# A change to a kernel

A Trainium2 kernel in raw Bass. Each change is traced through the code before it is run; then its result is given, and at the end why.

## The inputs

From the reference program:

~~~python
D_MODEL = 2048
BATCH = 1
SEQ = 512
DEPTH = 2
DEC_BATCH = 8
DEC_SEQ = 1
PAST_LEN = 4096
PAGE_SIZE = 128
HEAD_DIM = 128
H_HG = 4
H_ML = 6
H_RT = 6
W_HG = H_HG * HEAD_DIM
W_ML = H_ML * HEAD_DIM
W_RT = H_RT * HEAD_DIM
D_MIX = W_HG + W_ML + W_RT
CONV_W = 4
HG_CHUNK = 16
CHUNK = 64
ROPE_BASE = 10000.0
EPS = 1e-6
COL_SIZES = (W_HG, W_HG, W_HG,
             W_ML, W_ML, W_ML, H_ML, H_ML,
             W_RT, W_RT, W_RT,
             D_MIX)
N_IN = sum(COL_SIZES)
kernel_name = 'hymba_hgrn2_mlstm_retnet_step'
_drawn_inputs = setup_inputs
def setup_inputs(seed: int = 0) -> dict:
    key = jax.random.key(seed)
    ks = jax.random.split(key, 24)
    def nrm(k, shape, s):
        return s * jax.random.normal(k, shape, dtype=jnp.float32)
    return {
        'x_prompt': nrm(ks[0], (BATCH, SEQ, D_MODEL), 1.0),
        'x_sample': nrm(ks[1], (DEC_BATCH, DEC_SEQ, D_MODEL), 1.0),
        'state_hgrn': nrm(ks[2], (DEPTH, DEC_BATCH, H_HG, HEAD_DIM, HEAD_DIM), 0.5),
        'state_mlstm_C': nrm(ks[3], (DEPTH, DEC_BATCH, H_ML, HEAD_DIM, HEAD_DIM), 0.5),
        'state_mlstm_n': nrm(ks[4], (DEPTH, DEC_BATCH, H_ML, HEAD_DIM), 0.5),
        'state_mlstm_m': nrm(ks[5], (DEPTH, DEC_BATCH, H_ML), 1.0),
        'state_mlstm_conv': nrm(ks[6], (DEPTH, DEC_BATCH, CONV_W - 1, 2 * W_ML), 1.0),
        'state_ret': nrm(ks[7], (DEPTH, DEC_BATCH, H_RT, HEAD_DIM, HEAD_DIM), 0.5),
        'c_prompt': nrm(ks[8], (BATCH, D_MODEL), 1.0),
        'c_sample': nrm(ks[9], (DEC_BATCH, D_MODEL), 1.0),
        'g_norm': 1.0 + nrm(ks[10], (DEPTH, D_MODEL), 0.02),
        'w_ada': nrm(ks[11], (DEPTH, D_MODEL, 3 * D_MODEL), 0.5 * D_MODEL ** -0.5),
        'b_ada': nrm(ks[12], (DEPTH, 3 * D_MODEL), 0.02),
        'w_in': nrm(ks[13], (DEPTH, D_MODEL, N_IN), D_MODEL ** -0.5),
        'hgrn_lb': nrm(ks[14], (DEPTH, W_HG), 1.0),
        'mlstm_conv_w': nrm(ks[15], (DEPTH, CONV_W, 2 * W_ML), CONV_W ** -0.5),
        'mlstm_conv_b': nrm(ks[16], (DEPTH, 2 * W_ML), 0.02),
        'mlstm_b_i': nrm(ks[17], (DEPTH, H_ML), 0.1),
        'mlstm_b_f': jnp.linspace(3.0, 6.0, H_ML, dtype=jnp.float32)[None, :] + nrm(ks[18], (DEPTH, H_ML), 0.1),
        'mlstm_skip': 1.0 + nrm(ks[19], (DEPTH, W_ML), 0.02),
        'w_gn': 1.0 + nrm(ks[20], (DEPTH, D_MIX), 0.02),
        'w_out': nrm(ks[21], (DEPTH, D_MIX, D_MODEL), D_MIX ** -0.5),
        'g_final': 1.0 + nrm(ks[22], (D_MODEL,), 0.02),
    }
def setup_inputs(seed=0):
    import zlib
    import numpy as np
    out = dict(_drawn_inputs(seed))
    spreads = {}
    factors = {'mlstm_skip': 8.0, 'w_gn': 8.0, 'g_final': 2.826}
    for name, (base, spread) in spreads.items():
        noise = np.random.default_rng([zlib.crc32(name.encode()), seed]).standard_normal(out[name].shape)
        drawn = base * np.exp(spread * noise) if base else spread * noise
        out[name] = __import__('jax').numpy.asarray(drawn.astype(out[name].dtype))
    for name, factor in factors.items():
        out[name] = (out[name] * factor).astype(out[name].dtype)
    return out
~~~

## The kernel

This version passes the check below. Parts that the changes do not touch are left out, as marked.

~~~python
from contextlib import ExitStack
import numpy as np
import concourse.bass as bass
from concourse import mybir
F32 = mybir.dt.float32
F32R = mybir.dt.float32r
U8 = mybir.dt.uint8
ALU = mybir.AluOpType
ACT = mybir.ActivationFunctionType
P = 128
DEPTH, D, T, NS, HD = 2, 2048, 512, 8, 128
KB = D // P
TOK = T + NS
HALF = TOK // 2
# ... lines 15 to 26 left out
PAD = CONV_W - 1
# ... lines 28 to 30 left out
LEVELS = 7
ADA_N = 512
ADA_GROUPS = 2 * D // ADA_N
ADA_K = 2
ADA_PIECES = KB // ADA_K
ADA_SLOTS = 5
# ... lines 37 to 43 stand in the diff
LOW_FIRST = 4
TILES = 4 * NH + KB
R_GN, R_SKIP, R_CW = 0, NH, NH + H_ML
# ... lines 47 to 53 left out
C_ONE = C_SUM + 9
# ... lines 55 to 69 left out
def constants():
# ... lines 71 to 75 left out
    lm = np.zeros((128, LEVELS * 128), f)
    for v in range(LEVELS):
# ... lines 78 to 102 left out
def program(nc, x_prompt, x_sample, st_hg, st_c, st_n, st_m, st_conv, st_rt, c_prompt, c_sample, g_norm,
# ... lines 104 to 106 left out
    with ExitStack() as ctx:
        def sb(name, *shape, dt=F32):
            return ctx.enter_context(nc.sbuf_tensor(name, list(shape), dt))
        def sem(name):
            return ctx.enter_context(nc.semaphore(name))
        pj = ctx.enter_context(nc.psum_tensor("pj", [P, 4, 512], F32))
        mx = ctx.enter_context(nc.psum_tensor("mx", [P, 4, 512], F32))
        cst = sb("cst", P, N_CST)
        lmask = sb("lmask", P, LEVELS * 128, dt=U8)
        with nc.sbuf_tensor("rows", [P, 2 * KB * TOK], F32) as rows_t:
            pass
        hh = sb("hh", P, KB, TOK, dt=F32R)
# ... lines 119 to 126 stand in the diff
        x0, x1 = xv[:, 0:PAD + TOK], xv[:, PAD + TOK:2 * (PAD + TOK)]
        v, q, k = (xv[:, 2 * PAD + m * TOK:2 * PAD + (m + 1) * TOK] for m in (2, 3, 4))
        t1, t2, t3, t4 = (sb(n, P, TOK) for n in ("t1", "t2", "t3", "t4"))
        with nc.sbuf_tensor("whi_third", [P, LEVELS * T], F32R) as third_t:
            pass
        whi_third = third_t[:, T * 2 + 384:T * 2 + 384 + KB * P]
        lev = sb("lev", P, LEVELS, T)
        qd, dt = sb("qd", P, T), sb("dt", P, T)
        z, zw = sb("z", P, TOK), sb("zw", P, TOK)
        a = t1[:, 0:T].rearrange("p (c t) -> p c t", c=NC)
        kt = t2[:, 0:T].rearrange("p (c t) -> p c t", c=NC)
# ... lines 138 to 140 left out
        with nc.sbuf_tensor("wlo_third", [P, KB * P], F32R) as wlo_third:
            pass
# ... lines 143 to 147 left out
        levf = lev[:].rearrange("p a b -> p (a b)")
        q_pairs = levf[:, 0:2 * HD]
        rope_t = levf[:, 2 * HD:2 * HD + 2 * TOK]
        iw = levf[:, 2 * HD + 2 * TOK:2 * HD + 2 * TOK + T]
        with nc.sbuf_tensor("spare_piece", [P, D], F32) as spare_t:
            pass
# ... lines 154 to 167 left out
        gate_a = levf[:, LEVELS * T - 512:LEVELS * T]
# ... lines 169 to 189 left out
        def y_tile(n):
            return (x0, x1)[n][:, 0:TOK] if n < 2 else (t1, t2, t3, t4)[n % 4][:]
        ident = cst[:, C_ID:C_ID + 128]
        ones = cst[:, C_ONE:C_ONE + 128]
        pair = cst[0:GR, C_PAIR:C_PAIR + 2]
        ssum = cst[:, C_SUM:C_SUM + 9]
# ... lines 196 to 202 stand in the diff
        gate_used, gate_added, gate_tr, gate_ready = sem("gate_used"), sem("gate_added"), sem("gate_tr"), sem("gate_ready")
        ada_used = sem("ada_used")
        adb_in = [sem(f"adb_in{j}") for j in range(ADA_SLOTS)]
        raw_in = [sem(f"raw_in{j}") for j in range(2)]
        hi_done, lo_done = sem("hi_done"), sem("lo_done")
# ... lines 208 to 213 left out
        xt_ready, xt_taken = sem("xt_ready"), sem("xt_taken")
        silu_log, silu_sig, silu_exp = sem("silu_log"), sem("silu_sig"), sem("silu_exp")
        sct_made, sct_ready, sct_taken = sem("sct_made"), sem("sct_ready"), sem("sct_taken")
        init_done, lb_diff, lb_ln = sem("init_done"), sem("lb_diff"), sem("lb_ln")
        lb_log, lb_exp = sem("lb_log"), sem("lb_exp")
        prm_tr, prm_taken = sem("prm_tr"), sem("prm_taken")
# ... lines 220 to 225 stand in the diff
        head_done = sem("head_done")
        ps = {n: sem("p_" + n) for n in ("score", "tr", "u", "o", "back", "cback",
# ... lines 228 to 237 left out
        fin_act, fin_dve = sem("fin_act"), sem("fin_dve")
        half_done = sem("half_done")
# ... lines 240 to 250 stand in the diff
        FIN_BANKS = (mx[:, 0], mx[:, 1], pj[:, 0], pj[:, 1], mx[:, 2], pj[:, 2], pj[:, 3])
        def fin_place(i):
            return i % 5 if i < FIN_EARLY else (i - FIN_EARLY + 5) % 7
# ... lines 254 to 262 left out
        def scorec(l, h, x):
            per = [LEVELS + 1 if k == "hg" else 1 for k in KINDS]
            return l * sum(per) + sum(per[:h]) + x
        def fold(m):
            if m == 0:
                return t3[:, 0:T]
            if m == LEVELS:
# ... lines 270 to 273 left out
        def ada_slot(piece):
            s = piece % ADA_SLOTS
            first = 2 * ADA_N * s if s < 3 else (2 * (PAD + TOK) if s == 3 else 0)
            at = (levf if s < 3 else xv)[:, first:first + 2 * ADA_N]
            return at.rearrange("p (k n) -> p k n", k=ADA_K)
        def ada_quarter(piece_pair):
# ... lines 280 to 292 stand in the diff
            return 3 * (h - FIRST_ML) + x
        def head_of(l, h):
            kind = KINDS[h]
            i = KINDS[:h].count(kind)
# ... lines 297 to 311 left out
        def _(e):
            def load(t, par, src):
                e.wait_ge(lo_done, t - 1)
                for b in range(2):
                    e.dma_start(raw[:, 2 * par + b, :].rearrange("p (k n) -> p k n", k=KB // 2),
                                src[:, b * KB // 2:(b + 1) * KB // 2, :]).then_inc(raw_in[par], 16)
            def params(l):
                for r0, r1, src in (
                        (R_GN, R_SKIP, w_gn[l].rearrange("(r d) -> r d", d=HD)),
                        (R_SKIP, R_CW, skip[l].rearrange("(r d) -> r d", d=HD)),
                        (R_CW, R_CB, conv_w[l].rearrange("j (r d) -> (j r) d", d=HD)),
                        (R_CB, R_NORM, conv_b[l].rearrange("(r d) -> r d", d=HD)),
                        (R_NORM, R_LB, g_norm[l].rearrange("(r d) -> r d", d=HD)),
                        (R_LB, N_PRM, hgrn_lb.rearrange("l (r d) -> (l r) d", d=HD))):
                    e.dma_start(prow[r0:r1, :], src).then_inc(prm_in, 16)
                e.dma_start(brow[0:3 * KB, :], b_ada[l].rearrange("(r d) -> r d", d=HD)).then_inc(prm_in, 16)
                e.dma_start(brow[3 * KB:N_BIAS, :], g_final.rearrange("(r d) -> r d", d=HD)).then_inc(prm_in, 16)
            def first_tiles(l, tiles=(0, 1)):
                for j in tiles:
                    col = COLS[KINDS[0]][j]
                    for b in range(2):
                        e.dma_start(raw[:, 2 * j + b, :].rearrange("p (k n) -> p k n", k=KB // 2),
                                    w_in[l].rearrange("(k p) n -> p k n", p=P)[:, b * KB // 2:(b + 1) * KB // 2, col:col + HD]
                                    ).then_inc(raw_in[j], 16)
            def first_piece(p):
                at = piece_at[piece_slot[p]]
# ... lines 338 to 345 stand in the diff
                src = w_ada[0].rearrange("(k p) n -> p k n", p=P)[:, ks * i:ks * (i + 1), c0:c0 + count * P]
                e.dma_start(at.rearrange("p (k n) -> p k n", k=ks), src).then_inc(piece_in[piece_slot[p]], 16)
            e.dma_start(cst[:], cst_d).then_inc(const_in, 16)
            e.dma_start(crow[0:1, :], c_prompt).then_inc(c_in, 16)
# ... lines 350 to 365 stand in the diff
                wo = w_out[l].rearrange("(k p) n -> p k n", p=P)
                if l:
# ... lines 368 to 416 left out
                if l == 0:
                    e.wait_ge(lm_taken, 1)
# ... lines 419 to 422 left out
                for h in range(NH):
# ... lines 424 to 437 left out
                    if h == 0:
                        if l == 0:
                            e.wait_ge(piece_used, FIRST_PIECES)
# ... lines 441 to 448 left out
                    def gate_load(x):
# ... lines 450 to 452 left out
                        if session == 0:
                            e.wait_ge(prm_taken, 2 * (l + 1))
# ... lines 455 to 457 left out
                        for j, at in enumerate((gate_a, gate_b)):
                            e.dma_start(at, w_ada[l].rearrange("(k p) n -> p k n", p=P)
                                        [:, 2 * k + j, 2 * D + 512 * block:2 * D + 512 * (block + 1)]).then_inc(gate_in[j], 16)
# ... lines 461 to 468 left out
                    for j in range(2):
                        if (l, h, j) == (0, 0, 0):
                            continue
                        if h + 1 < NH:
                            nk, ni = KINDS[h + 1], KINDS[:h + 1].count(KINDS[h + 1])
# ... lines 474 to 490 left out
                def ada_load(piece):
                    if piece == 4:
                        e.wait_ge(out_added, l * KB + 2)
                    if piece >= ADA_SLOTS:
                        e.wait_ge(ada_used, piece - ADA_SLOTS + 1)
                    n, s = divmod(piece, ADA_PIECES)
                    e.dma_start(ada_slot(piece), w_ada[1].rearrange("(k p) n -> p k n", p=P)
                                [:, ADA_K * s:ADA_K * (s + 1), n * ADA_N:(n + 1) * ADA_N]).then_inc(adb_in[piece % ADA_SLOTS], 16)
                def ada_loads(first, quarters):
                    if l:
                        return first
                    upto = min(2 * sum(ada_quarter(p) < quarters for p in range(ADA_PAIRS)) + ADA_SLOTS, 2 * ADA_PAIRS)
                    for piece in range(first, upto):
                        ada_load(piece)
                    return max(first, upto)
# ... lines 506 to 511 left out
                if l == 0:
                    for piece in range(4):
                        ada_load(piece)
# ... lines 515 to 519 left out
                for n in range(2, KB):
# ... lines 521 to 525 left out
                    if n == 4 and l + 1 < DEPTH:
                        params(l + 1)
                    if n >= KB - 2 and l + 1 < DEPTH:
                        e.wait_ge(lo_done, (l + 1) * TILES - (KB - 1 - n))
                        first_tiles(l + 1, (n - KB + 2,))
# ... lines 531 to 542 left out
        def _(e):
            def low(t, par):
# ... lines 545 to 547 left out
                w = raw[:, 2 * par:2 * par + 2, :].rearrange("p a b -> p (a b)")
# ... lines 549 to 551 left out
                last.then_inc(lo_done, 1)
# ... lines 553 to 569 left out
        def _(e):
            def quarter(par, part, ready=None, parts=4):
                for kb in range(KB // parts * part, KB // parts * (part + 1)):
                    if ready is not None:
                        ready(kb)
                    for b in range(2):
                        for m, (w, x) in enumerate(((whi, hh), (wlo, hh), (whi, hl))):
                            last = e.matmul(pj[:, 2 * par + b, 0:HALF], w[:, par, kb * P:(kb + 1) * P],
                                            x[:, kb, b * HALF:(b + 1) * HALF],
# ... lines 579 to 589 left out
            last.then_inc(sct_ready, 1)
# ... lines 591 to 593 left out
            last.then_inc(sct_ready, 1)
# ... lines 595 to 600 left out
            e.wait_ge(sct_made, 1)
            e.wait_ge(sct_taken, 1)
            def norm(n):
                e.wait_ge(prm_taken, 4 if n else 2)
                for m, src in enumerate((zw, z)):
                    e.wait_ge(sq_acc, 2 * n + m + 1)
                    for b in range(2):
# ... lines 608 to 613 stand in the diff
                    e.wait_ge(prm_in, 128)
                    tr(mx[:, 1, 0:N_PRM], prow[0:N_PRM, :], N_PRM)
                    tr(mx[:, 1, 128:128 + N_BIAS], brow[0:N_BIAS, :], N_BIAS).then_inc(prm_tr, 1)
# ... lines 617 to 620 left out
                def first_piece(p):
                    block, which, i, ks = piece_of(p)
                    u = 2 * block + which
                    n, pieces = column_block(u)[2:]
                    e.wait_ge(piece_in[piece_slot[p]], 16 * (loads_of(p) + 1))
                    if i == 0 and u >= 2:
                        e.wait_ge(mod_made, u - 1)
                    for x in range(ks):
                        w = piece_at[piece_slot[p]].rearrange("p (k c j n) -> p k j c n", k=ks, j=4, n=P)[:, x]
                        for j in range(4):
                            last = e.matmul(mx[32 * j:32 * j + 32, 2 + which, 0:n].rearrange("p (c n) -> p c n", n=P),
                                            sct[:, ks * i + x, :], w[:, j], start=(i == 0 and x == 0), stop=(p == pieces - 1 and x == ks - 1))
                    last.then_inc(piece_used, 1)
                def block_columns(u):
                    e.wait_ge(block_taken, u + 1)
                    for c in range(0, column_block(u)[2], P):
                        last = tr(mx[:, 2 + u % 2, c:c + P], (qd, dt)[u % 2][:, c:c + P], P)
                    last.then_inc(block_tr, 1)
# ... lines 639 to 655 left out
                def ada_pair(pair):
# ... lines 657 to 661 left out
                    for piece in (2 * pair, 2 * pair + 1):
                        e.wait_ge(adb_in[piece % ADA_SLOTS], 16 * (piece // ADA_SLOTS + 1))
                        for j in range(ADA_K):
                            kb = ADA_K * (piece % ADA_PIECES) + j
                            r = 32 * (kb % 4)
                            last = e.matmul(mx[r:r + 32, n % 2, :], sct[:, kb, :], ada_slot(piece)[:, j, :],
                                            start=(kb < 4), stop=(kb >= KB - 4))
                        last.then_inc(ada_used, 1)
# ... lines 670 to 684 stand in the diff
                def tile(t, j, g, hooks):
                    tile_wait(t + j, j, g)
                    for part in range(8):
                        last = quarter(j % 2, part, parts=8)
                        if part == 7:
                            last.then_inc(tile_done, 1)
                        elif part % 2 and j == 3 and g % NH == NH - 1:
                            last.then_inc(z_quarter, 1)
                        for hook in hooks.get(part, ()):
                            hook()
                def third(t, g):
                    e.wait_ge(hi_done, t + 1)
                    for m, (w, x) in enumerate(((whi_third, hh), (whi_third, hl), (wlo[:, 0, :], hh))):
                        if m == 2:
                            e.wait_ge(lo_done, t + 1)
                        for kb in range(KB):
                            for b in range(2):
                                last = e.matmul(mx[:, b, 0:HALF], w[:, kb * P:(kb + 1) * P], x[:, kb, b * HALF:(b + 1) * HALF],
                                                start=(kb == 0 and m == 0), stop=(kb == KB - 1 and m == 2))
                    last.then_inc(tile_done, 1)
                def third_block(kb):
                    for b in range(2):
                        for m, (w, x) in enumerate(((whi_third, hh), (wlo_third, hh), (whi_third, hl))):
                            last = e.matmul(mx[:, b, 0:HALF], w[:, kb * P:(kb + 1) * P], x[:, kb, b * HALF:(b + 1) * HALF],
                                            start=(kb == 0 and m == 0), stop=(kb == KB - 1 and m == 2))
                    return last
                def by_pass(t, par, hooks):
                    e.wait_ge(hi_done, t + 1)
                    e.wait_ge(taken, 3)
                    for m, (w, x) in enumerate(((whi, hh), (whi, hl), (wlo, hh))):
                        if m == 2:
                            e.wait_ge(lo_done, t + 1)
                        for kb in range(KB):
                            for b in range(2):
                                last = e.matmul(pj[:, 2 * par + b, 0:HALF], w[:, par, kb * P:(kb + 1) * P],
                                                x[:, kb, b * HALF:(b + 1) * HALF],
# ... lines 721 to 725 left out
                def pair_block(kb):
                    firsts = [first for first, _ in FIRST_BLOCKS] if l == 0 else [0, 8]
                    if kb in firsts:
                        e.wait_ge(hs_ready, l * len(FIRST_BLOCKS) + firsts.index(kb) + 1)
                    e.wait_ge(h_ready, l * KB + kb + 1)
                    return [quarter(par, kb, parts=KB) for par in range(2)]
# ... lines 732 to 779 stand in the diff
                    for kb in range(KB):
                        last = pair_block(kb)
# ... lines 782 to 788 stand in the diff
                    e.wait_ge(head_done, l * NH + 2)
                    e.wait_ge(gates_in, (l + 1) * 64)
# ... lines 791 to 797 left out
                def forget_rows():
                    e.wait_ge(gsem["both"], l + 1)
                    for b in range(2):
                        last = e.matmul(mx[0:H_ML, 1 + b, 0:HALF], cst[0:2 * H_ML, C_ID + H_ML:C_ID + 2 * H_ML],
                                        g_both[:, b * HALF:(b + 1) * HALF], start=True, stop=True)
# ... lines 803 to 815 left out
                def hooks_of(h):
# ... lines 817 to 828 left out
                        def k_rows():
                            kw = kdec(LEVELS) if kind == "hg" else k
# ... lines 831 to 860 left out
                        def level_scores(vs_range):
                            def run():
                                for lv in vs_range:
# ... lines 864 to 866 left out
                                    else:
                                        e.wait_ge(vs["lev"], n * LEVELS + (lv + 1))
                                    if lv >= 3:
                                        e.wait_ge(vs["pred"], n * (LEVELS + 1) + (lv - 2))
                                    bank = (lv + 1) % 4
                                    for c in range(NC):
                                        for b in range(1 if lv + 1 == LEVELS else 2):
                                            s0 = c * CH + 64 * b
                                            t0_ = s0 + 64 if lv + 1 == LEVELS else s0
# ... lines 876 to 966 left out
                def out_part(n, part):
                    if part == 0:
                        e.wait_ge(lo_done, t0 + 4 * NH + n + 1)
# ... lines 970 to 984 left out
                def out_pass(m):
# ... lines 986 to 988 left out
                    if m == 2:
                        e.wait_ge(lo_done, t0 + 4 * NH + 3)
                    w, x = ((whi, hh), (whi, hl), (wlo, hh))[m]
                    for kb in range(KB):
                        for b in range(2):
                            last = e.matmul(pj[:, b, 0:HALF], w[:, 0, kb * P:(kb + 1) * P], x[:, kb, b * HALF:(b + 1) * HALF],
# ... lines 995 to 997 left out
                for n in range(KB if l == 0 else KB - 1):
                    for part in range(0 if n > 1 else 3, 3 if n == 2 else 4):
                        if n == 2:
                            out_pass(part)
                        else:
                            out_part(n, part)
                        if l == 0 and (n, part) == (10, 3):
                            e.wait_ge(gate_ready, 1)
                            params_next()
                        if l == 0:
                            for pair in range(ADA_PAIRS):
                                if n > 1 and ada_quarter(pair) == 4 * n + part - 6 + (n == 2):
                                    ada_pair(pair)
                if l == 0:
                    ada_pair(ADA_PAIRS - 2)
                    norm(1)
                    ada_pair(ADA_PAIRS - 1)
                    ada_columns(ADA_GROUPS - 1, (qd, dt), 1, 0)
            def turned(i):
# ... lines 1017 to 1021 left out
                elif fin_place(i) > 4:
# ... lines 1023 to 1028 left out
            def fin_sums(half):
                for b in ((0, 1), (2, 3, 4))[half]:
                    r = NS if b == 4 else P
                    for m, src in enumerate((zw, z)):
                        e.wait_ge(fin_acc, m * (half + 1) + 1)
                        last = e.matmul(mx[0:r, 3, b:b + 1], src[:, b * P:b * P + r], ones[:, 0:1], start=(m == 0), stop=(m == 1))
                last.then_inc(fin_sum, 1)
            def last_tile(b, kbs):
                for kb in kbs:
                    for m, (w, x) in enumerate(((whi, hh), (whi, hl), (wlo, hh))):
                        last = e.matmul(pj[:, 2 + b, 0:HALF], w[:, 1, kb * P:(kb + 1) * P], x[:, kb, b * HALF:(b + 1) * HALF],
                                        start=(kb == 0 and m == 0), stop=(kb == KB - 1 and m == 2))
                return last
            e.wait_ge(lo_done, DEPTH * TILES)
# ... lines 1043 to 1059 left out
        def _(e):
            def act(out, in_, func, **kw):
                return e.activation(out, in_, func, **kw)
            e.preload_act_table_set("natural_log_exp_and_others")
            e.drain().then_inc(taken, 2)
            e.wait_ge(sct_ready, 1)
            c_cols, c_log = t1[:, 0:9 * KB], t2[:, 0:9 * KB]
# ... lines 1067 to 1074 left out
            e.wait_ge(sct_ready, 2)
# ... lines 1076 to 1079 left out
            def high(t, half, par, used=True):
                e.wait_ge(raw_in[par], half * 32)
                if used:
                    e.wait_ge(tile_done, t - 1)
                act(high_of(t), raw[:, 2 * par:2 * par + 2, :].rearrange("p a b -> p (a b)"), ACT.Copy).then_inc(hi_done, 1)
            def high_o(l, kb):
                act(hh[:, kb, :], o[:, kb, :], ACT.Copy).then_inc(o_hi, 1)
            def norm(n):
                e.wait_ge(sq_sum, n + 1)
                for b in range(2):
                    act(t3[:, b * HALF:(b + 1) * HALF], mx[:, 3 * b if n else b, 0:HALF], ACT.Ln, scale=1.0 / D, bias=eps)
                e.drain()
                act(t3[:], t3[:], ACT.Exp, scale=-0.5).then_inc(rs_made, 1)
            def params(bank):
                act(prm[:], mx[:, bank, 0:N_PRM], ACT.Copy).then_inc(prm_taken, 1)
                act(bia[:], mx[:, bank, 128:128 + N_BIAS], ACT.Copy).then_inc(prm_taken, 1)
            def block_take(u):
                n, pieces = column_block(u)[2:]
                e.wait_ge(piece_used, pieces)
                if u >= 2:
                    e.wait_ge(block_tr, u - 1)
                act((qd, dt)[u % 2][:, 0:n], mx[:, 2 + u % 2, 0:n], ACT.Copy).then_inc(block_taken, 1)
            def ada_take(n, at, banks, before):
                e.wait_ge(ada_used, (before + n + 1) * ADA_PIECES)
                if n >= 2:
                    e.wait_ge(ada_sum, before + n - 1)
# ... lines 1106 to 1116 stand in the diff
                    for j in range(2):
                        high(l * TILES + j, l * TILES // 2 + 1, j)
                    norm(l)
                    ada_take(ADA_GROUPS - 1, (qd, dt), mx, 0)
# ... lines 1121 to 1131 stand in the diff
                    e.wait_ge(lb_diff, 1)
                    act(lbc[:, 2, :], lbc[:, 2, :], ACT.Exp, scale=-1.0)
                    e.drain()
# ... lines 1135 to 1137 left out
                def gate_logs():
# ... lines 1139 to 1145 left out
                    act(g_f.rearrange("p (b t) -> p b t", b=2), mx[0:H_ML, 1:3, 0:HALF], ACT.Copy)
# ... lines 1147 to 1160 left out
                def head(h):
                        kind, i, n, g, t0 = head_of(l, h)
                        hc = hc2[:, g % 2]
                        def take(j, dst, off, scale=1.0, swapped=None):
# ... lines 1165 to 1167 left out
                            for b in range(2):
                                cs = slice(b * HALF, (b + 1) * HALF)
                                last = act(dst[:, off + b * HALF:off + (b + 1) * HALF], src[b][:, 0:HALF],
                                           ACT.Copy, scale=scale)
                                if swapped is not None:
                                    act(swapped[0:64, cs], src[b][64:128, 0:HALF], ACT.Copy, scale=scale)
                                    last = act(swapped[64:128, cs], src[b][0:64, 0:HALF], ACT.Copy, scale=scale)
                            last.then_inc(taken, 1)
                            if h or j > 1:
                                high(t + 2, (t + 2) // 2 + 1, j % 2)
                            elif j == (0 if l else 1):
                                high(t0 + 3, (t0 + 3) // 2 + 1, 1)
                        def by_four(ap):
                            return ap.rearrange("p m (j x) -> p m j x", x=ap.shape[2] // 4)[:, :, :, 0:2]
                        def rows(scaled):
# ... lines 1183 to 1185 left out
                            vqk = xv[:, 2 * (PAD + TOK):2 * (PAD + TOK) + 3 * TOK].rearrange("p (m t) -> p m t", m=3)[:, :, T:TOK]
# ... lines 1187 to 1211 left out
                        def silu(dst, src, name, count):
                            e.wait_ge(vs[name], n + 1)
                            log1p_exp(dst, src).then_inc(as_["lg"], 1)
                            e.wait_ge(vs["ls"], count)
# ... lines 1216 to 1225 left out
                        elif kind == "ml":
# ... lines 1227 to 1229 left out
                            silu(t3[:], t1[:], "conv_q", 2 * n + 1)
# ... lines 1231 to 1234 left out
                            silu(t4[:], t2[:], "conv_k", 2 * n + 2)
                            take(2, v, 0)
                            rows("ml")
                        else:
# ... lines 1239 to 1241 left out
                            log1p_exp(t1[:], f).then_inc(as_["l1"], 1)
                            e.wait_ge(vs["d1"], n + 1)
                            act(t3[:], t2[:], ACT.Exp)
# ... lines 1245 to 1261 left out
                        log1p_exp(zw[:], z[:]).then_inc(as_["lgz"], 1)
# ... lines 1263 to 1274 left out
                        act(zw[:], zw[:], ACT.Exp).then_inc(as_["z"], 1)
# ... lines 1276 to 1279 left out
                for n in range(2, KB + 2):
                    if n < KB:
                        t = l * TILES + 4 * NH + n
                        high(t, t // 2 + 1, n % 2)
                    if l == 0:
                        if n == 11:
                            e.wait_ge(prm_tr, 2)
                            params(3)
# ... lines 1288 to 1290 left out
            for half in range(2):
                e.wait_ge(fin_sum, half + 1)
                parts = ((slice(0, P), slice(2 * half, 2 * half + 2)), (slice(0, NS), slice(4, 5)))[0:half + 1]
                for r, cs in parts:
                    act(sm[r, cs], mx[r, 3, cs], ACT.Ln, scale=1.0 / D, bias=eps[r])
# ... lines 1296 to 1304 left out
        def _(e):
            def tt(out, a_, b_, op):
                return e.tensor_tensor(out, a_, b_, op)
            def ts(out, a_, s1, s2, op0, op1=None):
                return e.tensor_scalar(out, a_, s1, s2, op0, op1) if op1 is not None else e.tensor_scalar(out, a_, s1, None, op0)
# ... lines 1310 to 1315 left out
            def chunk_sums(out, a_, r):
                for c in range(NC):
                    cs = slice(c * CH, (c + 1) * CH)
                    e.tensor_tensor_scan(out[:, cs], ones[r, :], a_[:, cs], 0.0, ALU.mult, ALU.add)
            M, A_, S_, MAX, MIN = ALU.mult, ALU.add, ALU.subtract, ALU.max, ALU.min
# ... lines 1321 to 1329 left out
            e.sem_inc(head_done, 1)
            e.wait_ge(silu_log, 1)
            c_cols, c_log = t1[:, 0:9 * KB], t2[:, 0:9 * KB]
# ... lines 1333 to 1336 left out
            e.drain().then_inc(sct_made, 1)
            def square(n, add=True):
                tt(zw[:] if n == 0 else z[:], o[:, n, :], o[:, n, :], M)
                e.drain()
                if n and add:
# ... lines 1342 to 1352 stand in the diff
                def add_block(u):
                    first, count, n, _pieces = column_block(u)
                    k0 = KB * (u % 2) + first
                    e.wait_ge(block_tr, u + 1)
# ... lines 1357 to 1364 stand in the diff
                else:
                    adds = mx[:, 2, 0:18 * KB].rearrange("p (k s) -> p k s", s=9)
                    e.wait_ge(ada_sum, ADA_GROUPS - 1)
                    e.wait_ge(prm_taken, 4)
                    tt(mod[:, 0:2 * KB - 4, :], adds[:, 0:2 * KB - 4], bias2[:, 0:2 * KB - 4], A_)
                    e.drain()
                    stt(ag[:, 0:KB - 4], mod[:, KB:2 * KB - 4, :], 1.0, prm2[:, 0:KB - 4], A_, M)
                    e.drain()
                hs_all = t4[:, 0:KB * NS].rearrange("p (k s) -> p k s", s=NS)
                if l:
                    tt(hs_all[:, 0:KB - 4], o[:, 0:KB - 4, T:TOK], ag[:, 0:KB - 4, 1:9], M)
                    e.drain()
                    e.wait_ge(rs_made, l + 1)
                else:
                    tt(hs_all, o[:, :, T:TOK], bc(t3[:, T:TOK], 1, KB), M)
                    e.drain()
# ... lines 1381 to 1386 stand in the diff
                        e.drain()
                        stt(ag[:, ks], mod[:, KB + first:KB + first + count, :], 1.0, prm2[:, ks], A_, M)
                        e.drain()
                    elif part:
                        e.wait_ge(ada_sum, ADA_GROUPS)
                        tt(mod[:, 2 * KB - 4:2 * KB, :], mx[:, 1, 9 * (2 * KB - 4):18 * KB].rearrange("p (k s) -> p k s", s=9), bias2[:, 2 * KB - 4:2 * KB], A_)
                        e.drain()
                        stt(ag[:, KB - 4:KB], mod[:, 2 * KB - 4:2 * KB, :], 1.0, prm2[:, KB - 4:KB], A_, M)
# ... lines 1395 to 1398 left out
                    stt(t1[:, 0:T], o[:, first, 0:T], ag[:, first, 0:1], t3[:, 0:T], M, M).then_inc(hn_ready, 1)
                    tt(hs, hs, bc(t3[:, T:TOK], 1, 8) if l else ag[:, ks, 1:9], M)
                    e.drain()
                    tt(hs, hs, mod[:, ks, 1:9], A_)
# ... lines 1403 to 1407 left out
                    for kb in range(first, first + count + 1):
                        if first < kb < first + count:
                            stt((t1, t2)[kb % 2][:, 0:T], o[:, kb, 0:T], ag[:, kb, 0:1], t3[:, 0:T], M, M).then_inc(hn_ready, 1)
                        if kb > first:
                            e.wait_ge(h_hi, l * KB + kb)
                            stt(hl[:, kb - 1, 0:T], (t1, t2)[(kb - 1) % 2][:, 0:T], mod[:, kb - 1, 0:1],
                                hh[:, kb - 1, 0:T].bitcast(F32), A_, S_).then_inc(h_ready, 1)
# ... lines 1415 to 1436 left out
                def gate_scans():
# ... lines 1438 to 1441 left out
                    e.tensor_tensor_scan(g_m[:, 0:T], g_f[:, 0:T], g_i[:, 0:T], 0.0, A_, MAX)
                    tt(g8[:, 6, :], g_f[:, T:TOK], m6[:], A_)
# ... lines 1444 to 1446 left out
                def gate_logarithms():
# ... lines 1448 to 1456 left out
                    tt(g4[:, 2, :], g4[:, 1, :], g4[:, 0, :], A_)
                    tt(iw6.rearrange("p (c t) -> p c t", c=NC), r6.rearrange("p (c t) -> p c t", c=NC),
                       bc(g4[:, 0, :], 2, CH), A_)
                    tt(g_src[:, 0:T].rearrange("p (c t) -> p c t", c=NC), g_u[:, 0:T].rearrange("p (c t) -> p c t", c=NC),
                       bc(g4[:, 1, :], 2, CH), A_)
# ... lines 1462 to 1482 left out
                def gate_sums(h):
                    if h >= FIRST_ML:
                        e.wait_ge(gate_used, l * SESSIONS + min(session_of(h, 3), SESSIONS))
                    for x in range(3 if h >= FIRST_ML else 0):
                        session = session_of(h, x)
                        if session < SESSIONS:
                            block, src = session // 8, mx[:, 3, x * P:(x + 1) * P]
                            if session % 8:
                                tt(gate_sum[:, block, :], gate_sum[:, block, :], src, A_)
# ... lines 1492 to 1494 left out
                for h in range(NH):
# ... lines 1496 to 1573 left out
                        else:
# ... lines 1575 to 1606 left out
                            e.sem_inc(vs["qk"], 1)
                            for lv in range(LEVELS):
                                e.wait_ge(ps["score"], scorec(l, h, lv + 2))
                                q_step(lv + 1)
                                e.drain().then_inc(vs["lev"] if lv + 1 < LEVELS else vs["kw"], 1)
# ... lines 1612 to 1626 left out
                            e.sem_inc(vs["a"], 1)
# ... lines 1628 to 1753 left out
                for n in range(KB if l == 0 else KB - 1):
# ... lines 1755 to 1768 left out
                    if l < DEPTH - 1:
                        if n >= KB - 2:
                            e.sem_inc(sq_acc, 1)
                    else:
                        if n == KB - 2:
                            e.sem_inc(fin_acc, 1)
# ... lines 1775 to 1779 left out
            def scaled_copies(first, last):
                for i in range(first, last, 2):
                    b, r = FIN[i][0], fin_rows(i)
                    e.wait_ge(fin_t, i + 1)
                    ts(fin_out(i), fin_bank(i)[r], sm[r, b:b + 1], None, M).then_inc(fin_dve, 1)
# ... lines 1785 to 1831 left out
~~~

## The check

Each version is built for the chip and then run in the instruction-level simulator with its race detector on. The run must end, and the outputs must be finite and agree with the reference within bounds. A version can fail by a data race, a semaphore race, a deadlock, NaN or inf, wrong values, a read of memory that it has not written, or a refusal by the build. The simulator fills memory that was never written with NaN and refuses most reads of bytes that still belong to an earlier tile. The race detector takes semaphore waits and drains, with what follows from them, as order. Queue order serves between TensorE's matmuls and transposes, except in the row-tile case below; on another engine it does not order a compute instruction's write after an earlier compute instruction's read, whatever the distance. It also counts as data races, when nothing orders them, two engines on one PSUM bank and 32-partition quadrant, reads included; two matmuls from different row tiles of one tiling mode into one bank and quadrant; and two Pool instructions in which different Q7 cores both read or both write the same 16 partitions, the cores being counted from each operand's start partition. A wait on an engine's compute instruction covers its earlier compute instructions. Most reads of SBUF or PSUM bytes last written under another tensor's name are refused, padding included.

## Change 1, to the kernel above

~~~diff
--- before.py
+++ after.py
@@ -37,7 +37,8 @@
 ADA_PAIRS = ADA_GROUPS * ADA_PIECES // 2
 ADA_LATE = 2
 FIRST_PIECES = 32
-FIRST_BLOCKS = ((0, 8), (8, 4), (12, 4))
+FIRST_BLOCKS = ((0, 4), (4, 4), (8, 4), (12, 4))
+ACT_SQUARES = 8
 SESSIONS = 32
 RAW = 4
 LOW_CUT = 4
@@ -119,8 +120,6 @@
         hl = sb("hl", P, KB, TOK, dt=F32R)
         o = sb("o", P, KB, TOK)
         raw = sb("raw", P, RAW, KB * P // 2)
-        with nc.sbuf_tensor("weight_pieces", [P, 4 * KB * P], F32) as pieces_t:
-            pass
         whi = sb("whi", P, 2, KB * P, dt=F32R)
         wlo = sb("wlo", P, 2, KB * P, dt=F32R)
         xv = sb("xv", P, 2 * (PAD + TOK) + 3 * TOK)
@@ -196,7 +195,7 @@
         spare = sem("spare")
         lm_taken, const_in, x_in, prm_in, gates_in = sem("lm_taken"), sem("const_in"), sem("x_in"), sem("prm_in"), sem("gates_in")
         c_in, lm_in = sem("c_in"), sem("lm_in")
-        piece_in = [sem(f"piece_in{j}") for j in range(14)]
+        piece_in = [sem(f"piece_in{j}") for j in range(10)]
         piece_used, block_taken, block_tr, mod_made = sem("piece_used"), sem("block_taken"), sem("block_tr"), sem("mod_made")
         gate_in = [sem(f"gate_in{j}") for j in range(2)]
         rows_saved, rows_in = sem("rows_saved"), sem("rows_in")
@@ -220,6 +219,7 @@
         ada_taken, ada_sum = sem("ada_taken"), sem("ada_sum")
         rs_made = sem("rs_made")
         sq_acc, sq_sum = sem("sq_acc"), sem("sq_sum")
+        sq_made = sem("sq_made")
         h_hi, hn_ready, h_ready, hs_ready = sem("h_hi"), sem("hn_ready"), sem("h_ready"), sem("hs_ready")
         taken = sem("taken")
         out_added = sem("out_added")
@@ -240,11 +240,8 @@
         xrow = rows_t[:, 0:4 * D].rearrange("p (b d) -> p b d", b=4)
         half_h = KB * TOK // 2
         crow, srow = rows_t[0:9, 2 * half_h:2 * half_h + D], rows_t[0:NS, 2 * half_h + D:2 * half_h + 2 * D]
-        piece_at = [raw[:, 2 * j:2 * j + 2, :].rearrange("p a b -> p (a b)") for j in range(2)]
-        piece_at += [pieces_t[:, j * D:(j + 1) * D] for j in range(4)]
-        piece_at += [rows_t[:, x:x + D] for x in (0, D, 8 * TOK, 12 * TOK, 24 * TOK, 28 * TOK)]
-        piece_at += [xv[:, 0:D], spare_t[:]]
-        piece_slot = [0, 1, 2, 3, 4, 5, 10, 11, 12, 13, 6, 7, 8, 9, 10, 11, 12, 13, 8, 9, 10, 11, 12, 13, 9, 11, 12, 13, 9, 11, 12, 13]
+        piece_at = [rows_t[:, kb * TOK:kb * TOK + D] for kb in range(0, 2 * KB, 4)] + [xv[:, 0:D], spare_t[:]]
+        piece_slot = [6, 7, 8, 9, 4, 5, 0, 1, 2, 3, 6, 7, 8, 9, 5, 1, 2, 3, 6, 7, 8, 9, 2, 6, 3, 7, 8, 9, 3, 7, 8, 9]
         yrow, ysrow = xrow, srow
         FIN = [(b, m) for b in (0, 1, 4, 2, 3) for m in range(4)]
         FIN_EARLY = 8
@@ -280,13 +277,14 @@
             pair = piece_pair | 1
             return 3 + pair * 53 // 29 if pair < ADA_PAIRS - ADA_LATE else 4 * KB - 6
         def piece_of(piece):
-            if piece < 16:
-                return 0, piece // 8, piece % 8, 2
-            return 1 + (piece - 16) // 8, piece // 4 % 2, piece % 4, 4
+            return piece // 8, piece // 4 % 2, piece % 4, 4
         def column_block(u):
             first, count = FIRST_BLOCKS[u // 2]
-            pieces = 8 * (u + 1) if u < 2 else 16 + 4 * (u - 1)
-            return first, count, count * P // 4, pieces
+            return first, count, count * P // 4, 4 * (u + 1)
+        def square_of(kb):
+            if kb < KB - 6:
+                return (t1, t2)[kb % 2][:]
+            return levf[:, (kb - KB + 6) * TOK:(kb - KB + 7) * TOK]
         def loads_of(piece):
             return piece_slot[:piece].count(piece_slot[piece])
         def session_of(h, x):
@@ -338,8 +336,10 @@
                 earlier = [x for x in range(p) if piece_slot[x] == piece_slot[p]]
                 if earlier:
                     e.wait_ge(piece_used, earlier[-1] + 1)
-                elif piece_slot[p] in (6, 7, 8, 9):
+                elif piece_slot[p] < 4:
                     e.wait_ge(xt_ready, KB)
+                elif piece_slot[p] < 6:
+                    e.wait_ge(sct_ready, 2)
                 block, which, i, ks = piece_of(p)
                 first, count = FIRST_BLOCKS[block]
                 c0 = which * D + first * P
@@ -350,16 +350,14 @@
             e.dma_start(crow[1:9, :], c_sample).then_inc(c_in, 16)
             e.dma_start(srow, x_sample.rearrange("b t d -> (b t) d")).then_inc(x_in, 16)
             e.dma_start(xrow, x_prompt[0].rearrange("(b p) d -> p b d", p=P)).then_inc(x_in, 16)
+            params(0)
+            first_tiles(0)
             for p in range(FIRST_PIECES):
                 first_piece(p)
-                if p == 5:
-                    params(0)
-                if p == 11:
+                if p == 15:
+                    e.wait_ge(sq_sum, 1)
                     e.dma_start(levf[:, 0:LEVELS * 128], lm_d).then_inc(lm_in, 16)
                 if p == 9:
-                    e.wait_ge(piece_used, 2)
-                    first_tiles(0)
-                if p == 15:
                     load(2, 0, w_in[0].rearrange("(k p) n -> p k n", p=P)[:, :, COLS[KINDS[0]][2]:COLS[KINDS[0]][2] + HD])
             for l in range(DEPTH):
                 wi = w_in[l].rearrange("(k p) n -> p k n", p=P)
@@ -608,6 +606,16 @@
                         last = e.matmul(mx[:, 3 * b if n else b, 0:HALF], ones, src[:, b * HALF:(b + 1) * HALF],
                                         start=(m == 0), stop=(m == 1))
                 last.then_inc(sq_sum, 1)
+            def norm_first():
+                e.wait_ge(prm_taken, 2)
+                for kb in range(KB - 4, KB):
+                    e.wait_ge(sq_made, ACT_SQUARES - KB + kb + 1)
+                    for b in range(2):
+                        e.matmul(mx[:, b, 0:HALF], ones, square_of(kb)[:, b * HALF:(b + 1) * HALF], start=(kb == KB - 4), stop=False)
+                e.wait_ge(sq_acc, 2)
+                for b in range(2):
+                    last = e.matmul(mx[:, b, 0:HALF], ones, zw[:, b * HALF:(b + 1) * HALF], start=False, stop=True)
+                last.then_inc(sq_sum, 1)
             for l in range(DEPTH):
                 t0 = l * TILES
                 def params():
@@ -670,15 +678,16 @@
                     if n and pair % 4 == 1:
                         ada_columns(n - 1, (qd, dt), 2, 0)
                 if l == 0:
-                    for p in range(16):
+                    params()
+                    for p in range(7):
                         first_piece(p)
-                        if p == 9:
+                        if p == 5:
                             block_columns(0)
-                            params()
-                        if p == 12:
-                            norm(0)
+                    norm_first()
+                    first_piece(7)
                     block_columns(1)
-                    first_piece(16)
+                    first_piece(8)
+                    first_piece(9)
                 def tile_wait(t, j, g):
                     e.wait_ge(lo_done, t + 1)
                     e.wait_ge(taken, g * 4 + (j + 1))
@@ -732,48 +741,54 @@
                 tile_wait(t0, 0, l * NH)
                 tile_wait(t0 + 1, 1, l * NH)
                 if l == 0:
-                    pair_block(0)
+                    for kb in range(4):
+                        pair_block(kb)
+                    for p in (10, 11):
+                        first_piece(p)
+                    e.wait_ge(lo_done, 3)
+                    third_block(0)
+                    block_columns(2)
+                    for p in range(12, 15):
+                        first_piece(p)
+                        third_block(p - 11)
+                    first_piece(15)
+                    first_piece(16)
+                    block_columns(3)
+                    pair_block(4)
                     first_piece(17)
-                    pair_block(1)
+                    pair_block(5)
                     first_piece(18)
-                    pair_block(2)
+                    pair_block(6)
+                    third_block(4)
                     first_piece(19)
-                    pair_block(3)
+                    pair_block(7)
                     first_piece(20)
-                    e.wait_ge(lo_done, 3)
-                    e.wait_ge(rs_made, 1)
-                    third_block(0)
+                    block_columns(4)
+                    third_block(5)
                     first_piece(21)
-                    pair_block(4)
+                    third_block(6)
                     first_piece(22)
-                    third_block(1)
+                    third_block(7)
                     first_piece(23)
-                    pair_block(5)
-                    third_block(2)
-                    block_columns(2)
-                    block_columns(3)
                     first_piece(24)
-                    pair_block(6)
+                    block_columns(5)
+                    pair_block(8)
                     first_piece(25)
-                    third_block(3)
+                    pair_block(9)
                     first_piece(26)
-                    pair_block(7)
+                    pair_block(10)
                     first_piece(27)
-                    third_block(4)
-                    block_columns(4)
-                    pair_block(8)
+                    pair_block(11)
                     first_piece(28)
-                    pair_block(9)
+                    block_columns(6)
                     first_piece(29)
-                    third_block(5)
                     first_piece(30)
-                    third_block(6)
+                    third_block(8)
                     first_piece(31)
-                    pair_block(10)
-                    block_columns(5)
-                    pair_block(11)
-                    for kb in range(7, 10):
-                        third_block(kb)
+                    third_block(9)
+                    block_columns(7)
+                    third_block(10)
+                    third_block(11)
                     for kb in range(12, KB):
                         last = pair_block(kb)
                 else:
@@ -782,7 +797,7 @@
                 last[0].then_inc(tile_done, 1)
                 last[1].then_inc(tile_done, 1)
                 if l == 0:
-                    for kb in range(10, KB):
+                    for kb in range(12, KB):
                         last = third_block(kb)
                     last.then_inc(tile_done, 1)
                 def gate_rows_project():
@@ -1106,11 +1121,14 @@
                 act(at[n % 2][:, 0:512], banks[:, n % 2, :], ACT.Copy).then_inc(ada_taken, 1)
             for l in range(DEPTH):
                 if l == 0:
-                    block_take(0)
                     e.wait_ge(prm_tr, 1)
                     params(1)
-                    for j in range(2):
-                        high(j, 1, j, False)
+                    high(0, 1, 0, False)
+                    e.wait_ge(sct_made, 1)
+                    for kb in range(KB - ACT_SQUARES, KB):
+                        act(square_of(kb), o[:, kb, :], ACT.Square).then_inc(sq_made, 1)
+                    high(1, 1, 1, False)
+                    block_take(0)
                     norm(0)
                     block_take(1)
                 else:
@@ -1121,11 +1139,11 @@
                 for kb in range(KB):
                     e.wait_ge(hn_ready, l * KB + kb + 1)
                     act(hh[:, kb, 0:T], (t1, t2)[kb % 2][:, 0:T], ACT.Identity, bias=mod[:, kb, 0:1]).then_inc(h_hi, 1)
-                    if l == 0 and kb == 2:
+                    if l == 0 and kb == 3:
                         high(2, 2, 0, False)
-                    if l == 0 and kb in (7, 11):
-                        block_take(2 if kb == 7 else 4)
-                        block_take(3 if kb == 7 else 5)
+                    if l == 0 and kb in (3, 7, 11):
+                        block_take(kb // 4 * 2 + 2)
+                        block_take(kb // 4 * 2 + 3)
                     if l and kb == KB - 1:
                         high(l * TILES + 2, l * TILES // 2 + 2, 0, False)
                 if l:
@@ -1342,11 +1360,14 @@
                     tt(zw[:], zw[:], z[:], A_)
                     e.drain()
             e.wait_ge(sct_taken, 1)
-            for kb in range(KB):
+            for kb in range(KB - ACT_SQUARES):
                 e.wait_ge(xt_taken, kb + 1)
-                square(kb, kb < KB - 1)
-                if kb >= KB - 2:
-                    e.sem_inc(sq_acc, 1)
+                square(kb)
+            for kb in range(KB - ACT_SQUARES, KB - 4):
+                e.wait_ge(sq_made, ACT_SQUARES - KB + kb + 1)
+                tt(zw[:], zw[:], square_of(kb), A_)
+                e.drain()
+            e.sem_inc(sq_acc, 2)
             for l in range(DEPTH):
                 bias2 = bc(bia[:, 0:3 * KB], 2, 9)
                 prm2 = bc(prm[:, R_NORM:R_NORM + KB], 2, 9)
@@ -1357,8 +1378,6 @@
                     tt(mod[:, k0:k0 + count, :], mx[:, 2 + u % 2, 0:n].rearrange("p (k x) -> p k x", x=32)[:, :, 0:9],
                        bias2[:, k0:k0 + count], A_).then_inc(mod_made, 1)
                 if l == 0:
-                    e.wait_ge(lm_in, 16)
-                    ts(lmask[:], levf[:, 0:LEVELS * 128], 0.5, None, ALU.is_gt).then_inc(lm_taken, 1)
                     e.wait_ge(prm_taken, 2)
                     add_block(0)
                     e.wait_ge(rs_made, 1)
@@ -1381,6 +1400,9 @@
                 for part, (first, count) in enumerate(FIRST_BLOCKS if l == 0 else ((0, 8), (8, 8))):
                     ks = slice(first, first + count)
                     if l == 0:
+                        if part == 2:
+                            e.wait_ge(lm_in, 16)
+                            ts(lmask[:], levf[:, 0:LEVELS * 128], 0.5, None, ALU.is_gt).then_inc(lm_taken, 1)
                         if part:
                             add_block(2 * part)
                         add_block(2 * part + 1)
~~~

### Trace

1. Hunks in order.
 - Constants: `FIRST_BLOCKS` becomes four blocks of 4; `ACT_SQUARES = 8`.
 - `pieces_t` alias over `whi`/`wlo` goes. `piece_in` falls to 10 semaphores; `sq_made` is new.
 - `piece_at`: eight slots in `rows_t`, one in `xv`, one in `spare_t`; new `piece_slot`.
 - `piece_of`, `column_block`, new `square_of` (t1, t2, `levf`).
 - SP: waits for slots 0-3 and 4-5, earlier `params(0)` and `first_tiles(0)`, mask load behind `sq_sum`.
 - PE: `norm_first` (mx banks 0, 1); new order of pieces, pair blocks and third blocks.
 - ACT: eight `Square` instructions; moved `high` and `block_take`.
 - DVE: eight squares, four adds, `sem_inc(sq_acc, 2)`, mask compare moved to part 2.

2. Shapes. A piece is ks = 4, count = 4: 4·4·128 = 2048 = D. In the PE rearrange c = 1, and n = 4·128/4 = 128, so `mx[32j.., 2+which, 0:128]` matches. `add_block` views 128 columns as k = 4, x = 32, matching count 4. Piece 31 gives block 3, which 1, i 3. `pieces` is 4(u+1): 4, 8, ..., 32, agreeing with FIRST_PIECES.

3. Slot bounds. Slot s in `rows_t` starts at 2080s: slot 7 is 14560..16608, inside 16640. `xrow` is 0..8192 (slots 0-3), `crow` 8320..10368 (slot 4), `srow` 10368..12416 (slot 5 from 10400). Slots 6 and 7 touch no input. Slots 0-3 wait `xt_ready` KB. Slots 4 and 5 wait `sct_ready` 2. The transposes that precede that increment are left out. The squares read the sample columns of `o` after `sct_taken`, and ACT waits `sct_ready, 2` just ahead of the hidden copies, which fits `srow` being read by then.

4. Do pieces in `rows_t` get overwritten by `hh` and `hl`? The alias puts slots s and s+4 over kb 4s..4s+3 of `hh` and `hl`. Last users: slot 0 piece 6, slot 4 piece 4; slots 1 and 5 pieces 15 and 14; slots 2 and 6 pieces 22 and 23; slots 3 and 7 pieces 28 and 29. Part 0 needs blocks 0 and 1 (pieces 0-7), part 1 pieces 0-15, part 2 0-23, part 3 0-31, each through `e.wait_ge(block_tr, u + 1)`. All are covered.

5. Slot reuse waits `earlier[-1] + 1`: piece 10 waits 1, 14 waits 6, 15 waits 8, 22 waits 17, 28 waits 25, 31 waits 28. PE issues pieces in number order, so no load waits on a later piece. The `loads_of` counts match the per-slot DMAs.

6. SP start. `first_tiles(0)` may go at once, because `raw` holds no pieces now. `params(0)` makes `prm_in` 128 from eight DMAs. `load(2, 0, ...)` after piece 9 waits `lo_done` 1, which needs `high(0)`, then Pool. `high(0)` needs only `prm_tr` and `raw_in[0]` 32, and PE runs `params()` first. No cycle.

7. Squares in memory. kb 8, 9 go to t1, t2; 10..15 to `levf[0:3120]`, below 3584. t1 and t2 were `c_cols`/`c_log`; ACT waits `sct_made`, put on a DVE drain. DVE waits `sq_made` kb-7 (1..4), PE 5..8; both fit eight increments. `levf[0:896]` is refilled only after `sq_sum` 1, behind DVE's drained reads of squares 10 and 11. `whi_third` covers 1408..3456, over squares 12-15. ACT writes it at kb 3, after `norm(0)` waited `sq_sum`, so PE's reads are finished.

8. Does ACT read `o` before its own writes have landed? `act(square_of(kb), o[:, kb, :], ACT.Square)` has no `xt_taken` wait and no drain before it. DVE shows no line taking the transposed input, and only ScalarE and VectorE can read PSUM, as the PSUM page of the Trainium skill states, so ACT writes `o` in hidden lines 1076-1079. Order comes partly through PE: it waits `sct_taken`, and its hidden transpose loop probably waits `xt_taken` for bank reuse before `prm_tr`, which ACT awaits. The last few blocks may rest on ACT's queue alone, with the two `params` copies, `high(0)` and four squares between. The vector page measures staleness between adjacent instructions, removed by one intervening op, for DVE; it gives no distance rule for ACT. The line that would decide is hidden, so this stays open.

9. `norm_first`. Banks 0 and 1 start at kb 12, add 13-15, then `zw` with stop. `prm_taken` 2 frees bank 1. DVE drains before `sem_inc(sq_acc, 2)`; later `norm(1)` waits 3 and 4, consistent. The sum covers kb 0..11 in `zw` and 12..15 directly: sixteen blocks, each once.

10. Banks 2 and 3. Piece 8 (u = 2) waits `mod_made` 1, piece 12 waits 2, 16 waits 3, 20 waits 4, 24 waits 5, 28 waits 6. `block_columns(u)` follows ACT's `block_taken`. Piece 16 precedes `block_columns(3)` but needs only `add_block(2)`, whose `block_tr` 3 is already issued. No crossing.

11. Cross-engine progress. ACT at kb 3 runs `high(2)`, then `block_take(2)` (piece_used 12) and `block_take(3)` (16). PE has issued pair blocks 0-3, needing `h_ready` 4, reachable in part 0 because the loop ends on `h_hi` 4. PE then issues pieces 10, 11, waits `lo_done` 3, and issues 12-15. At kb 7, blocks 4 and 5 need 20 and 24; PE issues piece 24 (`mod_made` 5) before `block_columns(5)`, and DVE part 2 reaches `add_block(4)` first. At kb 11, blocks 6 and 7 need 28 and 32; pieces 28-31 need `mod_made` 6, from `add_block(5)`. All advance.

12. Third blocks. Is `rs_made` missed before `third_block(0)` overwrites banks 0 and 1? The pair blocks wait `hs_ready`, which DVE gives after `e.wait_ge(rs_made, 1)`, so ACT's reads precede. Blocks 1-3 follow pairs 0-3, 4 follows 6, 5-7 follow 7, 8-11 follow 11, 12-15 come last. Each occurs once.

13. `hs_ready` for layer 1 starts at 4 + 1, since `len(FIRST_BLOCKS)` is now 4. The boundary at each part reuses t1 after `h_hi` of the previous part's last block, which orders ACT's reads. The mask compare waits `lm_in` and runs before SP's `lm_taken` wait can matter.

14. Weighing. Slots, counts, banks and progress close. The riskiest new access is ACT's square of `o` for kb 12-15. PE's `prm_tr` chain orders the earlier blocks if the hidden waits are as inferred; for the last ones no printed line closes it, so a data race is the alternative. With several ACT instructions between and everything else traced clean, the forecast leans to a pass.

Verdict before the run: it passes the check (chance of passing: 60 in 100).

### Result

The version failed with a data race.

~~~text
RaceCondition: Single-core race (core 0)
READ(o) without proper synchronization with prior op WRITE(o) which is Activation instruction #19, but this READ is only synchronized with Activation instructions through #18.
Prior Instruction I-22659 : ACT Activation wait:S[xt_ready]>=13 out=[dt.float32@o_set+6240:[[8320, 128], [1, 512]]] in=[dt.float32@pj_set:[[2048, 128], [1, 512]], 0, 1, 0] func=ActivationFunctionType.Copy  update:S[xt_taken]++1
Current Instruction I-22676 : ACT Activation out=[dt.float32@lev_set+1040:[[3584, 128], [1, 520]]] in=[dt.float32@o_set+6240:[[8320, 128], [1, 520]], 0, 1, 0] func=ActivationFunctionType.Square  update:S[sq_made]++1
~~~

## Trying a fix

Step 8 found it: `act(square_of(kb), o[:, kb, :], ACT.Square)` at offset 6240 = 12·520 is kb 12. Its writer is Activation #19, with `xt_ready` 13, while order reaches only #18. ScalarE must finish its own copies first; one drain covers every square.

~~~diff
--- before.py
+++ after.py
@@ -1126,4 +1126,5 @@
                     high(0, 1, 0, False)
                     e.wait_ge(sct_made, 1)
+                    e.drain()
                     for kb in range(KB - ACT_SQUARES, KB):
                         act(square_of(kb), o[:, kb, :], ACT.Square).then_inc(sq_made, 1)
~~~

The drain orders all earlier ScalarE copies into `o`, prompt and sample columns, before all eight squares. It adds no semaphore count and no memory, and what it waits for is already issued on ScalarE, so it closes no cycle. The remaining risk is a second race behind the first, likely in the reuse of `levf` or in Pool's left-out waits; the printed orders there hold, so a pass is favoured. Chance of passing: 81 in 100.

The patched version passed the check.

The run confirms that one drain before the eight squares is enough for the check; the patched version was not run on a chip. The patch cures the fault and keeps all of the change. It also makes the first square wait for `high(0, 1, 0, False)`, whose result the squares do not need. The passing run leaves no second race of the kind the forecast named.

## Why change 1 failed

The check's own rule decides: waits and drains are order, and on ScalarE queue order is not. Before the change DVE squared each block behind `e.wait_ge(xt_taken, kb + 1)`, which ordered it.

Harm on a chip is unclear: the Trainium skill measures stale reads between consecutive instructions, removed on DVE by one intervening op. At least ten ACT instructions likely stand between here.

The trace in hindsight. Step 8 reached the place: "The last few blocks may rest on ACT's queue alone". It then declared "The line that would decide is hidden", and step 14 leaned to a pass on "several ACT instructions between". That set a measurement about DVE staleness against the check's own rule, under which distance orders nothing. The printed code was enough to fear it: the new ACT loop has neither the old DVE loop's wait nor an `e.drain()`, whereas `norm(n)` drains between its `Ln` and the `Exp` that reads it in place.

Step 8's "four squares between" is also right only for block 12; block 15 has seven squares before its own. A recount of the piece slots, `sq_made` counts and `levf` offsets in steps 3, 5 and 7 finds no error, and the patched version shows no second fault there.

To carry over. When a change moves a read onto the engine that wrote the data, look for a wait or drain that covers the last such write; the waits that ordered the old reader do not come along, and a chain through another engine may stop a few buffers short.
